# A change to a kernel

A Trainium2 kernel in Tile. Each change is traced through the code before it is run; then its result is given, and at the end why.

## The reference

~~~python
import math
import jax, jax.numpy as jnp
from jax import lax
import numpy as np
D_MODEL = 1024
BATCH = 1
SEQ = 2048
DEPTH = 1
GRID_W = 64
ROPE_THETA = 10000.0
Q_BLOCK = 128
EPS = 1e-6
MLA_HEADS = 8
Q_LORA = 384
KV_LORA = 256
MLA_NOPE = 64
MLA_ROPE = 32
MLA_V = 64
MLA_QK = MLA_NOPE + MLA_ROPE
GQA_HEADS = 8
GQA_KV_HEADS = 2
GQA_HD = 64
IN_SPLITS = (Q_LORA, KV_LORA, MLA_ROPE, GQA_HEADS * GQA_HD, GQA_KV_HEADS * GQA_HD, GQA_KV_HEADS * GQA_HD)
IN_WIDTH = sum(IN_SPLITS)
MLA_OUT = MLA_HEADS * MLA_V
GQA_OUT = GQA_HEADS * GQA_HD
MIX_WIDTH = MLA_OUT + GQA_OUT
D_FF = int(math.ceil((8 * D_MODEL / 3) / 256) * 256)
kernel_name = "hybrid_mla_gqa_axial_encoder_block"
def rmsnorm(x, g):
    xf = x.astype(jnp.float32)
    y = xf * lax.rsqrt(jnp.mean(xf * xf, axis=-1, keepdims=True) + EPS)
    return (y * g.astype(jnp.float32)).astype(x.dtype)
def axial_angles(rows, d_rot):
    d_ax = d_rot // 2
    inv = ROPE_THETA ** (-(jnp.arange(0, d_ax, 2, dtype=jnp.float32) / d_ax))
    row = jnp.repeat(jnp.arange(rows, dtype=jnp.float32), GRID_W)
    col = jnp.tile(jnp.arange(GRID_W, dtype=jnp.float32), rows)
    return row[:, None] * inv[None, :], col[:, None] * inv[None, :]
def rotate(x, ang):
    n = x.shape[-1] // 2
    c = jnp.cos(ang)[:, None, :].astype(x.dtype)
    s = jnp.sin(ang)[:, None, :].astype(x.dtype)
    x1, x2 = x[..., :n], x[..., n:]
    return jnp.concatenate([x1 * c - x2 * s, x1 * s + x2 * c], axis=-1)
def axial_rope(x, ang_r, ang_c):
    d_ax = x.shape[-1] // 2
    return jnp.concatenate([rotate(x[..., :d_ax], ang_r), rotate(x[..., d_ax:], ang_c)], axis=-1)
def blocked_attention(q, k, v, scale):
    B, S, H, D = q.shape
    Hk = k.shape[2]
    G = H // Hk
    Dv = v.shape[-1]
    nb = S // Q_BLOCK
    kf = k.astype(jnp.float32)
    vf = v.astype(jnp.float32)
    qb = q.reshape(B, nb, Q_BLOCK, Hk, G, D).transpose(1, 0, 3, 4, 2, 5)
    def one_block(qblk):
        s = jnp.einsum('bkgqd,bskd->bkgqs', qblk.astype(jnp.float32), kf) * scale
        p = jax.nn.softmax(s, axis=-1)
        return jnp.einsum('bkgqs,bskd->bkgqd', p, vf)
    o = lax.map(one_block, qb)
    o = o.transpose(1, 0, 4, 2, 3, 5).reshape(B, S, H * Dv)
    return o.astype(q.dtype)
def setup_inputs(seed: int = 0) -> dict:
    key = jax.random.key(seed)
    ks = jax.random.split(key, 20)
    L = DEPTH
    def w(k, shape, fan_in):
        return jax.random.normal(k, shape, jnp.float32) * (fan_in ** -0.5)
    def gain(k, n):
        return 1.0 + 0.02 * jax.random.normal(k, (L, n), jnp.float32)
    return {
        "x": jax.random.normal(ks[0], (BATCH, SEQ, D_MODEL), jnp.float32),
        "norm1_g": gain(ks[1], D_MODEL),
        "w_in": w(ks[2], (L, D_MODEL, IN_WIDTH), D_MODEL),
        "q_a_norm_g": gain(ks[3], Q_LORA),
        "w_q_b": w(ks[4], (L, Q_LORA, MLA_HEADS * MLA_QK), Q_LORA),
        "kv_a_norm_g": gain(ks[5], KV_LORA),
        "w_kv_b": w(ks[6], (L, KV_LORA, MLA_HEADS * (MLA_NOPE + MLA_V)), KV_LORA),
        "mla_q_norm_g": gain(ks[7], MLA_QK),
        "mla_k_norm_g": gain(ks[8], MLA_QK),
        "gqa_q_norm_g": gain(ks[9], GQA_HD),
        "gqa_k_norm_g": gain(ks[10], GQA_HD),
        "mla_out_norm_g": gain(ks[11], MLA_OUT),
        "gqa_out_norm_g": gain(ks[12], GQA_OUT),
        "w_o": w(ks[13], (L, MIX_WIDTH, D_MODEL), MIX_WIDTH),
        "norm2_g": gain(ks[14], D_MODEL),
        "w_gate": w(ks[15], (L, D_MODEL, D_FF), D_MODEL),
        "w_up": w(ks[16], (L, D_MODEL, D_FF), D_MODEL),
        "w_down": w(ks[17], (L, D_FF, D_MODEL), D_FF),
    }
def reference(x, norm1_g, w_in, q_a_norm_g, w_q_b, kv_a_norm_g, w_kv_b,
              mla_q_norm_g, mla_k_norm_g, gqa_q_norm_g, gqa_k_norm_g,
              mla_out_norm_g, gqa_out_norm_g, w_o, norm2_g, w_gate, w_up, w_down):
    B, S, _ = x.shape
    rows = S // GRID_W
    ang_r_mla, ang_c_mla = axial_angles(rows, MLA_ROPE)
    ang_r_gqa, ang_c_gqa = axial_angles(rows, GQA_HD)
    offsets = list(np.cumsum(IN_SPLITS)[:-1])
    for l in range(DEPTH):
        h = rmsnorm(x, norm1_g[l])
        p = h @ w_in[l]
        cq, ckv, kpe, gq, gk, gv = jnp.split(p, offsets, axis=-1)
        cq = rmsnorm(cq, q_a_norm_g[l])
        q_a = (cq @ w_q_b[l]).reshape(B, S, MLA_HEADS, MLA_QK)
        ckv = rmsnorm(ckv, kv_a_norm_g[l])
        kv = (ckv @ w_kv_b[l]).reshape(B, S, MLA_HEADS, MLA_NOPE + MLA_V)
        k_nope, v_a = kv[..., :MLA_NOPE], kv[..., MLA_NOPE:]
        k_pe = jnp.broadcast_to(kpe[:, :, None, :], (B, S, MLA_HEADS, MLA_ROPE))
        k_a = jnp.concatenate([k_nope, k_pe], axis=-1)
        q_a = rmsnorm(q_a, mla_q_norm_g[l])
        k_a = rmsnorm(k_a, mla_k_norm_g[l])
        q_a = jnp.concatenate([q_a[..., :MLA_NOPE], axial_rope(q_a[..., MLA_NOPE:], ang_r_mla, ang_c_mla)], axis=-1)
        k_a = jnp.concatenate([k_a[..., :MLA_NOPE], axial_rope(k_a[..., MLA_NOPE:], ang_r_mla, ang_c_mla)], axis=-1)
        o_a = blocked_attention(q_a, k_a, v_a, MLA_QK ** -0.5)
        q_b = rmsnorm(gq.reshape(B, S, GQA_HEADS, GQA_HD), gqa_q_norm_g[l])
        k_b = rmsnorm(gk.reshape(B, S, GQA_KV_HEADS, GQA_HD), gqa_k_norm_g[l])
        v_b = gv.reshape(B, S, GQA_KV_HEADS, GQA_HD)
        q_b = axial_rope(q_b, ang_r_gqa, ang_c_gqa)
        k_b = axial_rope(k_b, ang_r_gqa, ang_c_gqa)
        o_b = blocked_attention(q_b, k_b, v_b, GQA_HD ** -0.5)
        mixed = jnp.concatenate([rmsnorm(o_a, mla_out_norm_g[l]), rmsnorm(o_b, gqa_out_norm_g[l])], axis=-1)
        x = x + mixed @ w_o[l]
        h2 = rmsnorm(x, norm2_g[l])
        x = x + (jax.nn.silu(h2 @ w_gate[l]) * (h2 @ w_up[l])) @ w_down[l]
    return x
_drawn_inputs = setup_inputs
def setup_inputs(seed=0):
    import zlib
    import numpy as np
    out = dict(_drawn_inputs(seed))
    spreads = {}
    factors = {'q_a_norm_g': 5.767,
     'kv_a_norm_g': 2.945,
     'mla_q_norm_g': 5.577,
     'mla_k_norm_g': 4.836,
     'gqa_q_norm_g': 4.744,
     'gqa_k_norm_g': 4.756,
     'mla_out_norm_g': 5.149,
     'gqa_out_norm_g': 5.424,
     'norm2_g': 5.124}
    for name, (base, spread) in spreads.items():
        noise = np.random.default_rng([zlib.crc32(name.encode()), seed]).standard_normal(out[name].shape)
        drawn = base * np.exp(spread * noise) if base else spread * noise
        out[name] = __import__('jax').numpy.asarray(drawn.astype(out[name].dtype))
    for name, factor in factors.items():
        out[name] = (out[name] * factor).astype(out[name].dtype)
    return out
~~~

## The kernel

This version passes the check below. Parts that the changes do not touch are left out, as marked.

~~~python
import math
from contextlib import ExitStack
import numpy as np
import concourse.bass as bass
import concourse.tile as tile
from concourse import mybir
from concourse.masks import make_identity
from concourse._compat import with_exitstack
F32 = mybir.dt.float32
F32R = mybir.dt.float32r
BF16 = mybir.dt.bfloat16
AF = mybir.ActivationFunctionType
ALU = mybir.AluOpType
AX = mybir.AxisListType
PSUM = bass.MemoryType.PSUM
DRAM = bass.MemoryType.DRAM
P = 128
S = 2048
NT = S // P
D = 1024
KD = D // P
QL, KVL, ROPE, NOPE, QK, VD = 384, 256, 32, 64, 96, 64
H = 8
HD = 64
GKV = 2
FF = 2816
NF = FF // P
NP = NF // 2
EPS = 1e-6
GRID_W = 64
TAB = 2 * HD + 2 * ROPE
VW = 130
CH = 512
NCH = S // CH
def _bc(ap, axis, shape):
    return ap.unsqueeze(axis).to_broadcast(shape)
@with_exitstack
# ... lines 38 to 44 left out
):
# ... lines 46 to 49 left out
    w_gate, w_up, w_down = w_gate[0], w_up[0], w_down[0]
    dram = ctx.enter_context(tc.tile_pool(name="dram", bufs=1, space=DRAM))
    const = ctx.enter_context(tc.tile_pool(name="const", bufs=1))
    d_qh = dram.tile([H, QK, S], F32, name="d_qh")
    d_ql = dram.tile([H, QK, S], F32, name="d_ql")
    d_kh = dram.tile([H, QK, S], F32, name="d_kh")
    d_kl = dram.tile([H, QK, S], F32, name="d_kl")
    d_gqh = dram.tile([H, HD, S], F32, name="d_gqh")
    d_gql = dram.tile([H, HD, S], F32, name="d_gql")
    d_gkh = dram.tile([GKV, HD, S], F32, name="d_gkh")
    d_gkl = dram.tile([GKV, HD, S], F32, name="d_gkl")
    d_v = dram.tile([H + GKV, P, NT, VW], F32, name="d_v")
    d_one = dram.tile([1, S], F32, name="d_one")
    d_x1 = dram.tile([NT, P, D], F32, name="d_x1")
    d_h = dram.tile([NCH, P, KD, CH], F32, name="d_h")
    d_g = dram.tile([2, 4, NP, P, CH], F32, name="d_g")
    ident = const.tile([P, P], F32, name="ident")
# ... lines 67 to 69 left out
    BANKS = {"sc": 4, "mx": 2, "px": 1, "py": 1}
    TURN = ["sc", "mx", "px", "sc", "sc", "mx", "sc", "py"]
    turn = [0]
    def pst(tag=None):
        uid[0] += 1
        if "a" in pools:
            return pools["a"].tile([P, CH], F32, tag="pa", name=f"pa_{uid[0]}")
        if tag is None:
            tag = TURN[turn[0] % len(TURN)]
            turn[0] += 1
        return pools["b"].tile([P, CH], F32, tag=tag, name=f"{tag}_{uid[0]}", bufs=BANKS[tag])
    def store(dst, src):
        nc.sync.dma_start(dst, src.bitcast(F32))
    def fetch(dst, src):
        nc.sync.dma_start(dst.bitcast(F32), src)
    NG = 23
    C_QA, C_KVA, C_MO, C_GO, C_N2, C_Q, C_K, C_IN = 0, 3, 5, 9, 13, 21, 22, 23
    grow1 = const.tile([KD, P], F32, name="grow1")
    grow = const.tile([NG, P], F32, name="grow")
    gcol = const.tile([P, NG + KD], F32, name="gcol")
    grq = const.tile([P, ROPE], F32, name="grq")
    grk = const.tile([P, ROPE], F32, name="grk")
    ggq = const.tile([P, HD], F32, name="ggq")
    ggk = const.tile([P, HD], F32, name="ggk")
# ... lines 94 to 97 left out
    def load_gains():
        for g, c, n in ((q_a_norm_g, C_QA, 3), (kv_a_norm_g, C_KVA, 2), (mla_out_norm_g, C_MO, 4),
                        (gqa_out_norm_g, C_GO, 4), (norm2_g, C_N2, 8)):
            nc.sync.dma_start(grow[c:c + n, :], g.rearrange("o (k p) -> (o k) p", p=P))
        nc.sync.dma_start(grow[C_Q:C_Q + 1, 0:NOPE], mla_q_norm_g[:, 0:NOPE])
        nc.sync.dma_start(grow[C_K:C_K + 1, 0:NOPE], mla_k_norm_g[:, 0:NOPE])
        nc.sync.dma_start(grq, mla_q_norm_g[0, NOPE:QK].partition_broadcast(P))
        nc.sync.dma_start(grk, mla_k_norm_g[0, NOPE:QK].partition_broadcast(P))
    small = ctx.enter_context(tc.tile_pool(name="small", bufs=4))
    def rstd(dst, src, n):
        uid[0] += 1
        m = src.shape[-1]
        v = small.tile([P, 16], F32, tag="rv", name=f"rv_{uid[0]}")[:, 0:m]
        t = small.tile([P, 16], F32, tag="rt", name=f"rt_{uid[0]}")[:, 0:m]
        nc.vector.tensor_scalar(out=v, in0=src, scalar1=1.0 / n, scalar2=EPS,
                                op0=ALU.mult, op1=ALU.add)
        nc.scalar.activation(out=t, in_=v, func=AF.Sqrt)
        nc.vector.reciprocal(dst, t)
        nc.vector.tensor_tensor(out=v, in0=v, in1=dst, op=ALU.mult)
        nc.vector.scalar_tensor_tensor(out=t, in0=v, scalar=-0.5, in1=dst, op0=ALU.mult, op1=ALU.mult)
        nc.vector.scalar_tensor_tensor(out=dst, in0=t, scalar=1.5, in1=dst, op0=ALU.add, op1=ALU.mult)
    def split_w(hi, lo, raw, col):
        nc.scalar.activation(out=hi, in_=raw, func=AF.Copy, scale=gcol[:, col:col + 1])
        nc.vector.scalar_tensor_tensor(out=lo, in0=raw, scalar=gcol[:, col:col + 1], in1=hi,
                                       op0=ALU.mult, op1=ALU.subtract)
    def mm3(dst, ah, al, bh, bl, first, last):
        nc.tensor.matmul(dst, ah, bh, start=first, stop=False)
        nc.tensor.matmul(dst, ah, bl, start=False, stop=False)
        nc.tensor.matmul(dst, al, bh, start=False, stop=last)
    def transpose_split(hi, lo, src, n):
        for b0 in range(0, n, 4):
            m = min(4, n - b0)
            tp = pst()
            for j in range(m):
                nc.tensor.transpose(tp[:, j * P:(j + 1) * P], src[:, (b0 + j) * P:(b0 + j + 1) * P], ident)
            hv = hi[:, b0:b0 + m, :].rearrange("p a b -> p (a b)")
            lv = lo[:, b0:b0 + m, :].rearrange("p a b -> p (a b)")
            nc.scalar.copy(hv, tp[:, 0:m * P])
            nc.vector.tensor_tensor(out=lv, in0=tp[:, 0:m * P], in1=hv, op=ALU.subtract)
    a_in, a_rest, a_ps = ExitStack(), ExitStack(), ExitStack()
    awi = a_in.enter_context(tc.tile_pool(name="awi", bufs=1))
    aw = a_rest.enter_context(tc.tile_pool(name="aw", bufs=1, side="right"))
    a1 = a_rest.enter_context(tc.tile_pool(name="a1", bufs=1, side="right"))
    a2 = a_rest.enter_context(tc.tile_pool(name="a2", bufs=2, side="right"))
    pools["a"] = a_ps.enter_context(tc.tile_pool(name="pa", bufs=8, space=PSUM))
    def gain_cols(src, c, n):
        gps = pst()
        nc.tensor.transpose(gps[:, 0:n], src, ident[:n, :n])
        nc.vector.tensor_copy(gcol[:, c:c + n], gps[:, 0:n])
    WIN = 1440
    wih = [awi.tile([P, WIN], F32R, name=f"wih{k}") for k in range(KD)]
    wil = [awi.tile([P, WIN], F32R, name=f"wil{k}") for k in range(KD)]
    wqh = [aw.tile([P, H * QK], F32R, name=f"wqh{k}") for k in range(3)]
    wql = [aw.tile([P, H * QK], F32R, name=f"wql{k}") for k in range(3)]
    wkh = [aw.tile([P, H * P], F32R, name=f"wkh{k}") for k in range(2)]
    wkl = [aw.tile([P, H * P], F32R, name=f"wkl{k}") for k in range(2)]
    slots = (("stg", a2), ("qst0", a1), ("stg", a2), ("qst1", a1), ("kst0", a1), ("kst1", a1))
    slot = [0]
    def load_w(w, k, cuts, hi, lo, col):
        for c0, c1 in cuts:
            tag, pool = slots[slot[0] % len(slots)]
            slot[0] += 1
            raw = pool.tile([P, c1 - c0], F32, tag=tag, name=f"raw_{col}_{k}_{c0}")
            nc.sync.dma_start(raw, w[k * P:(k + 1) * P, c0:c1])
            split_w(hi[:, c0:c1], lo[:, c0:c1], raw, col)
    st = {}
    def a_load(t):
        d = st[t] = {}
        d["x"] = xt = a2.tile([P, D], F32, tag="x", name=f"x_{t}")
        nc.sync.dma_start(xt, x[t * P:(t + 1) * P, :])
    def a_tab(t):
        d = st[t]
        d["tab"] = tab = a2.tile([P, TAB], F32, tag="tab", name=f"tab_{t}")
        nc.sync.dma_start(tab, rope_tab[t * P:(t + 1) * P, :])
    def a_t1(t):
        d = st[t]
        d["ss"] = ss = a2.tile([P, 4], F32, tag="ss", name=f"ss_{t}", bufs=3)
        junk = a1.tile([P, D], F32, tag="junk", name=f"jx_{t}")
        nc.scalar.activation(out=junk, in_=d["x"], func=AF.Square, accum_out=ss[:, 0:1])
        d["xh"] = a1.tile([P, KD, P], F32R, tag="xh", name=f"xh_{t}")
        d["xl"] = a1.tile([P, KD, P], F32R, tag="xl", name=f"xl_{t}")
        transpose_split(d["xh"], d["xl"], d["x"], KD)
    P_GQA = (("pg", 672, 512), ("pv", 1184, 256))
    P_MLA = (("pc", 0, 384), ("pk", 384, 288))
    def a_p(t, chunks):
        d = st[t]
        ss = d["ss"]
        for nm, c0, n in chunks:
# ... lines 186 to 189 left out
            if nm == "pc":
                d["craw"] = craw = a2.tile([P, 672], F32, tag="craw", name=f"craw_{t}")
                nc.vector.tensor_copy(craw[:, 0:384], pt[:, 0:384])
                junk = a1.tile([P, D], F32, tag="junk", name=f"jc_{t}")
                nc.scalar.activation(out=junk[:, 0:QL], in_=pt[:, 0:QL], func=AF.Square,
                                     accum_out=ss[:, 1:2])
            elif nm == "pk":
                nc.vector.tensor_copy(craw[:, 384:672], pt[:, 0:288])
                junk = a1.tile([P, D], F32, tag="junk", name=f"jk_{t}")
# ... lines 199 to 202 left out
    def a_scal1(t):
        d = st[t]
        d["r"] = r = a2.tile([P, 8], F32, tag="r", name=f"r_{t}", bufs=3)
# ... lines 206 to 208 left out
        for nm, g in (("tq", ggq), ("tk", ggk)):
            d[nm] = tg = a2.tile([P, 2 * HD], F32, tag=nm, name=f"{nm}_{t}")
# ... lines 211 to 216 left out
    def a_scal2(t):
        d = st[t]
        ss, r = d["ss"], d["r"]
        nc.vector.tensor_scalar(out=r[:, 2:5], in0=ss[:, 1:4], scalar1=r[:, 1:2], scalar2=None,
                                op0=ALU.mult)
        rstd(r[:, 5:6], r[:, 2:3], QL)
        rstd(r[:, 6:7], r[:, 3:4], KVL)
        nc.vector.tensor_scalar(out=r[:, 5:7], in0=r[:, 5:7], scalar1=r[:, 0:1], scalar2=None,
                                op0=ALU.mult)
        d["r2"] = r2 = a2.tile([P, 2], F32, tag="r2", name=f"r2_{t}", bufs=3)
        nc.vector.tensor_tensor(out=r2, in0=r[:, 5:7], in1=r[:, 5:7], op=ALU.mult)
    def rope(dst, src, cc, sn, nh, dim, nm, eng=None):
        eng = eng or nc.gpsimd
        t1 = a1.tile([P, H, HD], F32, tag="t1", name=f"t1_{nm}")
        t2 = a1.tile([P, H, HD], F32, tag="t2", name=f"t2_{nm}")
        n = dim // 4
        shp = [P, nh, dim]
        eng.tensor_tensor(out=t1[:, 0:nh, 0:dim], in0=src, in1=_bc(cc, 1, shp), op=ALU.mult)
# ... lines 235 to 240 left out
        eng.tensor_tensor(out=dst, in0=t1[:, 0:nh, 0:dim], in1=t2[:, 0:nh, 0:dim], op=ALU.add)
    def head_sums(dst, src, nh, dim, nm):
        junk = a1.tile([P, D], F32, tag="junk", name=f"jh_{nm}")
        jv = junk[:, 0:nh * dim].rearrange("p (h d) -> p h d", d=dim)
        nc.scalar.activation(out=jv, in_=src, func=AF.Square)
        nc.vector.tensor_reduce(out=dst, in_=jv, axis=AX.X, op=ALU.add)
    def a_gqa(t, eng=None):
        d = st[t]
        r = d["r"]
        d["gqo"] = gqo = a1.tile([P, H, HD], F32, tag="gqo", name=f"gqo_{t}")
        d["gko"] = gko = a1.tile([P, GKV, HD], F32, tag="gko", name=f"gko_{t}")
        hs = a2.tile([P, H + GKV], F32, tag="hs", name=f"hs_{t}")
# ... lines 253 to 263 left out
        d["vst"] = vst = a2.tile([P, H + GKV, VW], F32R, tag="stg", name=f"vst_{t}")
# ... lines 265 to 271 left out
    def a_t3(t):
        d = st[t]
        d["ch"] = a1.tile([P, 5, P], F32R, tag="ch", name=f"ch_{t}")
        d["cl"] = a1.tile([P, 5, P], F32R, tag="cl", name=f"cl_{t}")
        transpose_split(d["ch"], d["cl"], d["craw"], 5)
    def a_qkv(t):
# ... lines 278 to 280 left out
        d["qo"] = qo = a1.tile([P, H, QK], F32, tag="qo", name=f"qo_{t}")
        d["ko"] = ko = a1.tile([P, H, QK], F32, tag="ko", name=f"ko_{t}")
        hs = a2.tile([P, 2, H], F32, tag="hm", name=f"hm_{t}")
        rn = a2.tile([P, 2, H], F32, tag="rn", name=f"rn_{t}")
        kp = a2.tile([P, 1, ROPE], F32, tag="kp", name=f"kp_{t}")
# ... lines 286 to 334 left out
    def a_t4m(t, which="qk"):
        d = st.pop(t) if which[-1] == "k" else st[t]
        tok = slice(t * P, (t + 1) * P)
        for nm, src, col, dh, dl in (("q", d["qo"], C_Q, d_qh, d_ql), ("k", d["ko"], C_K, d_kh, d_kl)):
            if nm not in which:
                continue
            hi = a1.tile([QK, H, P], F32R, tag=f"{nm}st0", name=f"{nm}sh_{t}")
            lo = a1.tile([QK, H, P], F32R, tag=f"{nm}st1", name=f"{nm}sl_{t}")
# ... lines 343 to 354 left out
    def a_t4g(t):
        d = st[t]
        tok = slice(t * P, (t + 1) * P)
        hi = a1.tile([P, 5, P], F32R, tag="gst0", name=f"gsh_{t}")
        lo = a1.tile([P, 5, P], F32R, tag="gst1", name=f"gsl_{t}")
# ... lines 360 to 386 left out
    one = a1.tile([1, D], F32, tag="junk", name="one")
# ... lines 388 to 420 left out
    op = c_stack.enter_context(tc.tile_pool(name="op", reuse_waits="tile", bufs=2))
    bs = b_stack.enter_context(tc.tile_pool(name="bs", reuse_waits="tile", bufs=2))
    UN = NT // 2
    QHB, QLB = 3, 2
    EXB, PHB, PLB = 3, 5, 6
    AHEAD = 24
    EARLY = 12
    HEADAT = 12
    GQA = dict(
        S=-1.6, E=-0.05, C=0.6, B=1.2, Cq=0.85, Bp=1.9, A=1.4, M=1.7, R=0.65, Sh=1.6, Sc=1.9, px=5.45,
        py=7.45, X=0.6, Y=0.75, Z=0.7, T=3.6, D=1.49,
# ... lines 432 to 434 left out
    MLA = dict(
        S=-1.75, E=-0.05, C=0.7, B=1.4, Cq=0.8, Bp=1.4, A=1.35, M=-4.1, R=0.5, Sh=1.6, Sc=1.2, px=5.9,
        py=7.35, X=1.0, Y=1.1, Z=0.75, T=3.85, D=2.1,
# ... lines 438 to 440 left out
    ORDER = list(range(H, 2 * H)) + list(range(H))
    CHUNKS = len(ORDER) * NCH
    TOTAL = CHUNKS * NT
    WOAT = (TOTAL - 60, TOTAL - 40, TOTAL + 2, TOTAL + 4)
    heads, shared, late, late_v = {}, {}, [], []
    def load_head(n):
# ... lines 447 to 449 left out
        if h < H:
            hd["kh"] = kh = op.tile([QK + 1, S], F32R, tag="op0", name=f"kh_{h}")
            hd["kl"] = kl = op.tile([QK, S], F32R, tag="op1", name=f"kl_{h}")
# ... lines 453 to 455 left out
        else:
# ... lines 457 to 461 left out
            else:
                hd["kk"] = kk = op.tile([P, S], F32R, tag="op0", name=f"kk_{h}")
                hd["k1"] = k1 = op.tile([HD + 1, S], F32R, tag="op1", name=f"k1_{h}")
# ... lines 465 to 475 left out
        if one is not None:
            fetch(one, d_one)
            hd["v"] = v = op.tile([P, NT, VW], F32R, tag="opv", name=f"v_{h}")
# ... lines 479 to 485 left out
    def load_q(u, lo):
        n, c = divmod(u, NCH)
        h = ORDER[n]
        cs = slice(c * CH, (c + 1) * CH)
        if lo:
            ql = bs.tile([QK, CH], F32R, tag="ql", name=f"ql_{u}", bufs=QLB)
# ... lines 492 to 496 left out
        else:
            qh = bs.tile([P, CH], F32R, tag="qh", name=f"qh_{u}", bufs=QHB)
# ... lines 499 to 506 left out
    def mla(u):
        return heads_mla[u // NCH]
    heads_mla = [h < H for h in ORDER]
    def pace(u):
        return MLA if mla(u) else GQA
    def row_sum(i):
        return i % UN in pace(i // UN)["sums"]
    def block(m):
        u, r = divmod(m, NT)
        return (u, r % 4, r // 4) if u == 0 else (u, r // 4, r % 4)
    def max_mm(m):
        u, qt, kc = block(m)
        hd = heads[u // NCH]
        if m % NT == 0:
            cms[u] = (bs.tile([P, 4, 4], F32, tag="cm", name=f"cm_{u}"),
                      bs.tile([P, 4], F32, tag="cx", name=f"cx_{u}"))
# ... lines 523 to 527 left out
            nc.tensor.matmul(pm, qh[0:QK, qt_], hd["kh"][0:QK, ks], start=True, stop=True)
        else:
            nc.tensor.matmul(pm, qh[:, qt_], hd["kk"][:, ks], start=True, stop=True)
    def max_reduce(m):
        u, qt, kc = block(m)
        cm, cx = cms[u]
        nc.vector.tensor_reduce(out=cm[:, qt, kc:kc + 1], in_=pms.pop(m), axis=AX.X, op=ALU.max)
        if kc == 3:
            nc.vector.tensor_reduce(out=cx[:, qt:qt + 1], in_=cm[:, qt, :], axis=AX.X, op=ALU.max)
    def shift_mm(u):
        pcs[u] = pc = pst("mx")
        nc.tensor.transpose(pc[0:4, 0:P], cms.pop(u)[1], ident)
    def shift_row(u):
        cr = bs.tile([4, P], F32R, tag="cr", name=f"cr_{u}")
        nc.scalar.activation(out=cr, in_=pcs.pop(u)[0:4, 0:P], func=AF.Copy, scale=-1.0)
        dst = qs[u, 0][QK:QK + 1, :] if mla(u) else qs[u, 1][HD:HD + 1, :]
        nc.scalar.dma_start(dst.bitcast(F32).rearrange("o (a b) -> o a b", a=4), cr.bitcast(F32))
# ... lines 545 to 551 left out
            nc.tensor.matmul(ps, hd["kh"][0:QK, ks], ql, start=True, stop=False)
            nc.tensor.matmul(ps, hd["kl"][:, ks], qh[0:QK, :], start=False, stop=False)
            nc.tensor.matmul(ps, hd["kh"][:, ks], qh[0:QK + 1, :], start=False, stop=True)
# ... lines 555 to 557 left out
    def expo(g):
        i, e = divmod(g, 2)
        out = scs[g]
        if row_sum(i):
            if e == 0:
                exs[i] = bw.tile([P, 2, CH], F32, tag="ex", name=f"ex_{i}", bufs=EXB)
            out = exs[i][:, e]
        nc.scalar.activation(out=out, in_=scs.pop(g) if row_sum(i) else out, func=AF.Exp,
                             scale=(QK if mla(g // NT) else HD) ** -0.5)
    def part(tiles, tag, i, bufs):
        if i not in tiles:
            tiles[i] = bw.tile([P, 2, CH], F32R, tag=tag, name=f"{tag}_{i}", bufs=bufs)
        return tiles[i]
    def high(g):
        i, e = divmod(g, 2)
        nc.scalar.copy(part(phs, "ph", i, PHB)[:, e], scs[g])
    def low(g):
        i, e = divmod(g, 2)
        nc.vector.tensor_tensor(out=part(pls, "pl", i, PLB)[:, e], in0=scs.pop(g), in1=phs[i][:, e],
                                op=ALU.subtract)
    def high_unit(i):
        nc.scalar.copy(part(phs, "ph", i, PHB), exs[i])
    def low_unit(i):
        nc.gpsimd.tensor_tensor(out=part(pls, "pl", i, PLB), in0=exs.pop(i), in1=phs[i], op=ALU.subtract)
    def add(i):
# ... lines 583 to 589 left out
        else:
            acc = bw.tile([P, 2, CH], F32, tag="acc", name=f"acc_{u}")
# ... lines 592 to 596 left out
    def pv_high(g):
        u, kt = divmod(g, NT)
        if kt == 0:
            pxs[u] = pst("px")
        v = heads[u // NCH]["v"]
        nc.tensor.matmul(pxs[u], v[:, kt, 0:P], phs[g // 2][:, g % 2], start=kt == 0, stop=kt == NT - 1)
    def pv_low(g):
        u, kt = divmod(g, NT)
        i, e = divmod(g, 2)
        if kt == 0:
            pys[u] = pst("py")
        v, py = heads[u // NCH]["v"], pys[u][0:VD + 1, :]
        if row_sum(i):
            nc.tensor.matmul(py, tail1, phs[i][:, e], start=False, stop=False)
        nc.tensor.matmul(py, v[:, kt, VD:P + 1], pls[i][:, e], start=kt == 0, stop=kt == NT - 1)
        if e == 1:
            phs.pop(i)
            pls.pop(i)
    def out_copy(u):
        nc.scalar.copy(xs_[u % 2][0:VD, :], pxs[u][VD:P, :])
    def out_x(u):
        xs = xs_[u % 2]
        nc.vector.tensor_tensor(out=xs[0:VD, :], in0=pxs.pop(u)[0:VD, :], in1=xs[0:VD, :], op=ALU.add)
    def out_y(u):
        o65s[u] = o65 = bw.tile([VD + 1, CH], F32, tag="o65", name=f"o65_{u}")
        nc.vector.tensor_tensor(out=o65, in0=pys.pop(u)[0:VD + 1, :], in1=xs_[u % 2], op=ALU.add)
    def out_mm(u):
        o65 = o65s.pop(u)
        acc = accs.pop(u)[0]
        pts[u] = pt = pst("mx")
        pv = pt.rearrange("p (a b) -> p a b", b=P)
        for j in range(4):
            js = slice(j * P, (j + 1) * P)
            nc.tensor.transpose(pv[:, j, 0:VD + 1], o65[:, js], ident[0:VD + 1, 0:VD + 1])
            nc.tensor.matmul(pv[:, j, VD + 2:VD + 3], acc[:, 0, js], ones, start=True, stop=True)
    def out_div(u):
        n, c = divmod(u, NCH)
        col = heads[n]["col"]
        pv = pts.pop(u).rearrange("p (a b) -> p a b", b=P)
        rd = bw.tile([P, 4, 1], F32, tag="rd", name=f"rd_{u}")
        nc.vector.tensor_copy(rd, pv[:, :, VD + 2:VD + 3])
        nc.vector.tensor_tensor(out=rd, in0=pv[:, :, VD:VD + 1], in1=rd, op=ALU.add)
        nc.vector.reciprocal(rd, rd)
        nc.vector.tensor_tensor(out=o_sb[c][:, :, col:col + VD], in0=pv[:, :, 0:VD],
                                in1=rd.to_broadcast([P, 4, VD]), op=ALU.mult)
    wo = []
    raws = {}
    def load_wo(k):
        raws[k] = raw = (bw if k < 4 else cw).tile([P, D], F32, tag="ex" if k < 4 else "raw", name=f"wr_{k}",
                                                   bufs=EXB if k < 4 else 3)
        nc.sync.dma_start(raw, w_o[k * P:(k + 1) * P, :])
    def split_wo(k):
        wt = (op if k < 4 else gp).tile([P, 2, D], F32R, tag=f"op{k % 2}", name=f"wo_{k}")
        wo.append(wt)
        split_w(wt[:, 0], wt[:, 1], raws.pop(k), C_MO + k)
    cst = {}
    def c_mix(t):
        d = cst[t] = {}
        ms = op.tile([P, 2, KD, P], F32R, tag="opv", name=f"ms_{t}")
        d["mh"], d["ml"] = ms[:, 0], ms[:, 1]
        transpose_split(d["mh"], d["ml"], o_sb[t // 4][:, t % 4, :], KD)
# ... lines 658 to 666 left out
    for dst, src in late + late_v:
# ... lines 668 to 674 left out
    pools["b"] = ctx.enter_context(tc.tile_pool(name="pb", reuse_waits="tile", bufs=1, space=PSUM))
    a_t4m(t)
    a_rest.close()
    os_ = ctx.enter_context(tc.tile_pool(name="os", reuse_waits="tile", bufs=4, side="right"))
    o_sb = [os_.tile([P, 4, D], F32, tag="o", name=f"o_{c}") for c in range(NCH)]
    b0 = b_stack.enter_context(tc.tile_pool(name="b0", reuse_waits="tile", bufs=1))
    bw = b_stack.enter_context(tc.tile_pool(name="bw", reuse_waits="tile", bufs=2))
    ones = b0.tile([P, 1], F32, name="ones")
    nc.gpsimd.memset(ones, 1.0)
    tail1 = b0.tile([P, VD + 1], F32R, name="tail1")
    nc.gpsimd.memset(tail1[:, 0:VD].bitcast(F32), 0.0)
    nc.gpsimd.memset(tail1[:, VD:VD + 1].bitcast(F32), 1.0)
    xs_ = [b0.tile([VD + 1, CH], F32, name=f"xs{i}") for i in range(2)]
# ... lines 688 to 690 left out
    def at(key, fn, *args):
        key = max(key, latest.get(fn, key))
        latest[fn] = key
        ops.append((key, len(ops), fn, args))
        return key
# ... lines 696 to 738 left out
        for _, _, fn, args in ops:
# ... lines 740 to 742 left out
    gp = c_stack.enter_context(tc.tile_pool(name="gp", reuse_waits="tile", bufs=2))
    fw = ctx.enter_context(tc.tile_pool(name="fw", reuse_waits="tile", bufs=2, side="right"))
    cw = c_stack.enter_context(tc.tile_pool(name="cw", reuse_waits="tile", bufs=2))
    for k in range(4, KD):
        load_wo(k)
        split_wo(k)
    with tc.tile_pool(name="c1", reuse_waits="tile", bufs=1) as c1:
        gn2 = c1.tile([P, D], F32, name="gn2")
        nc.sync.dma_start(gn2, norm2_g[0].partition_broadcast(P))
        def c_stat(t):
            d = cst[t]
            o = o_sb[t // 4][:, t % 4, :]
            d["ss"] = ss = c1.tile([P, 4], F32, tag="css", name=f"css_{t}", bufs=4)
            junk = c1.tile([P, CH], F32, tag="cj", name=f"cj_{t}")
            for g in range(2):
                nc.scalar.activation(out=junk, in_=o[:, g * CH:(g + 1) * CH], func=AF.Square,
                                     accum_out=ss[:, g:g + 1])
            rstd(ss[:, 0:2], ss[:, 0:2], CH)
            d["x1"] = c1.tile([P, D], F32, tag="x1", name=f"x1_{t}", bufs=2)
            nc.sync.dma_start(d["x1"], x[t * P:(t + 1) * P, :])
        def c_proj(t):
            d = cst[t]
            x1, ss = d["x1"], d["ss"]
            for g in range(2):
                for n in range(2):
                    cs = slice(n * CH, (n + 1) * CH)
                    pt = pst()
                    for k in range(4 * g, 4 * g + 4):
                        mm3(pt, d["mh"][:, k, :], d["ml"][:, k, :], wo[k][:, 0, cs], wo[k][:, 1, cs],
                            k == 4 * g, k == 4 * g + 3)
                    nc.vector.scalar_tensor_tensor(out=x1[:, cs], in0=pt, scalar=ss[:, g:g + 1], in1=x1[:, cs],
                                                   op0=ALU.mult, op1=ALU.add)
            nc.sync.dma_start(d_x1[t], x1)
            h2 = o_sb[t // 4][:, t % 4, :]
            nc.scalar.activation(out=h2, in_=x1, func=AF.Square, accum_out=ss[:, 2:3])
            rstd(ss[:, 3:4], ss[:, 2:3], D)
            nc.vector.scalar_tensor_tensor(out=h2, in0=x1, scalar=ss[:, 3:4], in1=gn2,
                                           op0=ALU.mult, op1=ALU.mult)
            d["h2"] = h2
        def c_h2(t):
            d = cst.pop(t)
            hs = c1.tile([P, KD, P], F32, tag="hs", name=f"hs_{t}", bufs=2)
            for b0 in (0, 4):
                tp = pst()
                for j in range(4):
                    nc.tensor.transpose(tp[:, j * P:(j + 1) * P], d["h2"][:, (b0 + j) * P:(b0 + j + 1) * P], ident)
                nc.scalar.copy(hs[:, b0:b0 + 4, :].rearrange("p a b -> p (a b)"), tp)
            b, o = divmod(t * P, CH)
            nc.sync.dma_start(d_h[b, :, :, o:o + P], hs)
        c_stat(0)
        for t in range(NT):
# ... lines 794 to 797 left out
            if t > 0:
                c_h2(t - 1)
        c_h2(NT - 1)
    c_stack.close()
    SEVEN = {
        1: (((0, 1), (3, 1)), ((0, 1), (3, 1)), ((0, 1), (3, 1))),
        2: (((2, 1), (3, 1)), ((0, 1),), ((2, 1), (3, -1))),
        3: (((0, 1),), ((1, 1), (3, -1)), ((1, 1), (3, 1))),
        4: (((3, 1),), ((2, 1), (0, -1)), ((0, 1), (2, 1))),
        5: (((0, 1), (1, 1)), ((3, 1),), ((0, -1), (1, 1))),
        6: (((2, 1), (0, -1)), ((0, 1), (1, 1)), ((3, 1),)),
        7: (((1, 1), (3, -1)), ((2, 1), (3, 1)), ((0, 1),)),
    }
    HK = KD // 2
    def operand(hi, lo, terms, get, nm):
        src = get(terms[0][0])
        if len(terms) == 2:
            acc = fw.tile([P, CH], F32, tag="as", name=f"as_{nm}")
            av = acc if len(src.shape) == 2 else acc.rearrange("p (a b) -> p a b", b=src.shape[-1])
            nc.gpsimd.tensor_tensor(out=av, in0=src, in1=get(terms[1][0]),
                                    op=ALU.add if terms[1][1] > 0 else ALU.subtract)
            src = av
        nc.scalar.copy(hi, src)
        nc.vector.tensor_tensor(out=lo, in0=src, in1=hi, op=ALU.subtract)
    def small_operand(shape, terms, get, nm):
        hi = fw.tile(shape, F32R, tag="ah", name=f"ah_{nm}", bufs=5)
        lo = fw.tile(shape, F32R, tag="al", name=f"al_{nm}", bufs=5)
        operand(hi, lo, terms, get, nm)
        return hi, lo
    ORDER7 = (2, 5, 3, 4, 1, 6, 7)
    with tc.tile_pool(name="gu", reuse_waits="tile", bufs=1) as gu:
        hraw, bop = {}, {}
        def load_h(T):
            for kh in range(2):
                hraw[T, kh] = hr = os_.tile([P, HK, 2, CH], F32, tag="o", name=f"hr_{T}_{kh}")
                for th in range(2):
                    nc.sync.dma_start(hr[:, :, th, :], d_h[2 * T + th, :, kh * HK:(kh + 1) * HK, :])
        def tokens_operand(T, i):
            if T == 0:
                if i in ORDER7[5:]:
                    b = os_.tile([P, 2, HK, CH], F32R, tag="o", name=f"b{i}")
                    bop[i] = b[:, 0], b[:, 1]
                else:
                    bop[i] = tuple(gu.tile([P, HK, CH], F32R, name=f"b{i}{e}") for e in "hl")
            hi, lo = bop[i]
            for q in range(HK):
                operand(hi[:, q, :], lo[:, q, :], SEVEN[i][1],
                        lambda blk: hraw[T, blk // 2][:, q, blk % 2, :], f"b{T}_{i}_{q}")
        raws, cs = {}, {}
        def load_gu(j, nm, T):
            w = w_gate if nm == "g" else w_up
            raws[nm] = raw = fw.tile([P, 2, KD, P], F32, tag="raw", name=f"r{nm}_{T}_{j}")
            for fh in range(2):
                f = j + fh * NP
                nc.sync.dma_start(raw[:, fh], w[:, f * P:(f + 1) * P].rearrange("(k p) c -> p k c", p=P))
        def product(T, j, nm, i):
            raw = raws[nm]
            ah, al = small_operand([P, HK, P], SEVEN[i][0],
                                   lambda blk: raw[:, blk // 2, (blk % 2) * HK:(blk % 2 + 1) * HK, :],
                                   f"{nm}{T}_{j}_{i}")
            bh, bl = bop[i]
            pt = pst()
            for q in range(HK):
                mm3(pt, ah[:, q, :], al[:, q, :], bh[:, q, :], bl[:, q, :], q == 0, q == HK - 1)
            for blk, sign in SEVEN[i][2]:
                c = cs.get((nm, blk))
                if c is None:
                    cs[nm, blk] = c = gu.tile([P, CH], F32, tag="c", name=f"c{nm}_{T}_{j}_{blk}", bufs=12)
                    nc.scalar.activation(out=c, in_=pt, func=AF.Copy, scale=float(sign))
                else:
                    nc.vector.tensor_tensor(out=c, in0=c, in1=pt, op=ALU.add if sign > 0 else ALU.subtract)
        def finish(T, j):
            for blk in (1, 2, 3, 0):
                g, u = cs.pop(("g", blk)), cs.pop(("u", blk))
                nc.scalar.activation(out=g, in_=g, func=AF.Silu)
                nc.gpsimd.tensor_tensor(out=u, in0=u, in1=g, op=ALU.mult)
                nc.sync.dma_start(d_g[T, blk, j], u)
        load_h(0)
        for T in range(2):
            for j in range(NP):
                first, last = j == 0, j == NP - 1
                for nm in "gu":
                    load_gu(j, nm, T)
                if first or last:
                    for i in ORDER7:
                        if first and T == 0:
                            tokens_operand(0, i)
                        for nm in "gu":
                            product(T, j, nm, i)
                        if last and T == 0:
                            if i == ORDER7[0]:
                                load_h(1)
                            tokens_operand(1, i)
                else:
                    for nm in "gu":
                        for i in ORDER7:
                            product(T, j, nm, i)
                finish(T, j)
    with tc.tile_pool(name="dg", reuse_waits="tile", bufs=NP) as dg:
        for T in range(2):
            xc = [os_.tile([P, 4, D], F32, tag="o", name=f"xc_{T}_{th}") for th in range(2)]
            for th in range(2):
                for j in range(4):
                    nc.sync.dma_start(xc[th][:, j, :], d_x1[8 * T + 4 * th + j])
            gb = {}
            def g_block(blk, k):
                if (blk, k) not in gb:
                    gb[blk, k] = g = dg.tile([P, CH], F32, tag=f"g{blk}", name=f"g_{T}_{blk}_{k}")
                    nc.sync.dma_start(g, d_g[T, (0, 2, 1, 3)[blk], k])
                return gb[blk, k]
            order = (3, 5, 2, 6, 7, 1, 4) if T == 0 else (3, 5, 2, 4, 1, 6, 7)
            left = {blk: sum(blk == b for i in order for b, _ in SEVEN[i][2]) for blk in range(4)}
            for i in order:
                acc = [pst() for _ in range(4)]
                for k in range(NP):
                    wd = {}
                    def w_block(blk):
                        fh, dh = divmod(blk, 2)
                        wd[blk] = w = dg.tile([P, CH], F32, tag="rawd", name=f"wd_{T}_{i}_{k}_{blk}", bufs=6)
                        f = k + fh * NP
                        nc.sync.dma_start(w, w_down[f * P:(f + 1) * P, dh * CH:(dh + 1) * CH])
                        return w
                    bh, bl = small_operand([P, CH], SEVEN[i][1], w_block, f"w{T}_{i}_{k}")
                    ah, al = small_operand([P, CH], SEVEN[i][0], lambda blk: g_block(blk, k), f"t{T}_{i}_{k}")
# ... lines 922 to 933 left out
def _rope_table():
    def angles(d_rot):
        d_ax = d_rot // 2
        inv = np.float32(10000.0) ** (-(np.arange(0, d_ax, 2, dtype=np.float32) / np.float32(d_ax)))
        rows = S // GRID_W
        row = np.repeat(np.arange(rows, dtype=np.float32), GRID_W)
        col = np.tile(np.arange(GRID_W, dtype=np.float32), rows)
        return [row[:, None] * inv[None, :], col[:, None] * inv[None, :]]
    parts = []
# ... lines 943 to 948 left out
    return np.ascontiguousarray(np.concatenate(parts, axis=1).astype(np.float32))
_INS = ["x", "norm1_g", "w_in", "q_a_norm_g", "w_q_b", "kv_a_norm_g", "w_kv_b",
        "mla_q_norm_g", "mla_k_norm_g", "gqa_q_norm_g", "gqa_k_norm_g",
        "mla_out_norm_g", "gqa_out_norm_g", "w_o", "norm2_g", "w_gate", "w_up", "w_down"]
_OUTS = [((1, S, D), "float32")]
def kernel(**inputs):
# ... lines 955 to 959 left out
    for name, a in feeds:
        arrays[f"in_{name}_dram"] = a
        args.append(nc.dram_tensor(f"in_{name}_dram", a.shape, mybir.dt.from_np(a.dtype), kind="ExternalInput").ap())
    for i, (shape, dtype) in enumerate(_OUTS):
        dt = mybir.dt.from_np(np.dtype(dtype))
        args.append(nc.dram_tensor(f"out_{i}_dram", shape, dt, kind="ExternalOutput").ap())
# ... lines 966 to 970 left out
~~~

## The check

Each version is built for the chip and then run in the instruction-level simulator with its race detector on. The run must end, and the outputs must be finite and agree with the reference within bounds. A version can fail by a data race, a semaphore race, a deadlock, NaN or inf, wrong values, a read of memory that it has not written, or a refusal by the build. The simulator fills memory that was never written with NaN and refuses most reads of bytes that still belong to an earlier tile. Tile gives a tile its slot at its first write; tiles of one tag take their slots in the order in which the code first writes them, while other ready work may be reordered; a deadlock over slots is found when the kernel is built. The race detector takes semaphore waits and drains, with what follows from them, as order. Queue order serves between TensorE's matmuls and transposes, except in the row-tile case below; on another engine it does not order a compute instruction's write after an earlier compute instruction's read, whatever the distance. It also counts as data races, when nothing orders them, two engines on one PSUM bank and 32-partition quadrant, reads included; two matmuls from different row tiles of one tiling mode into one bank and quadrant; and two Pool instructions in which different Q7 cores both read or both write the same 16 partitions, the cores being counted from each operand's start partition. A wait on an engine's compute instruction covers its earlier compute instructions. Most reads of SBUF or PSUM bytes last written under another tensor's name are refused, padding included.

## Change 1, to the kernel above

~~~diff
--- before.py
+++ after.py
@@ -62,7 +62,9 @@
     d_one = dram.tile([1, S], F32, name="d_one")
     d_x1 = dram.tile([NT, P, D], F32, name="d_x1")
     d_h = dram.tile([NCH, P, KD, CH], F32, name="d_h")
-    d_g = dram.tile([2, 4, NP, P, CH], F32, name="d_g")
+    d_s = dram.tile([2, 7, P, KD // 2, CH], F32, name="d_s")
+    d_a = dram.tile([2, 7, NP, P, CH], F32, name="d_a")
+    d_w = dram.tile([7, NP, P, CH], F32, name="d_w")
     ident = const.tile([P, P], F32, name="ident")
     make_identity(nc, ident)
     uid = [0]
@@ -741,6 +743,35 @@
     c_mix(0)
     b_stack.close()
     gp = c_stack.enter_context(tc.tile_pool(name="gp", reuse_waits="tile", bufs=2))
+    SEVEN = {
+        1: (((0, 1), (3, 1)), ((0, 1), (3, 1)), ((0, 1), (3, 1))),
+        2: (((2, 1), (3, 1)), ((0, 1),), ((2, 1), (3, -1))),
+        3: (((0, 1),), ((1, 1), (3, -1)), ((1, 1), (3, 1))),
+        4: (((3, 1),), ((2, 1), (0, -1)), ((0, 1), (2, 1))),
+        5: (((0, 1), (1, 1)), ((3, 1),), ((0, -1), (1, 1))),
+        6: (((2, 1), (0, -1)), ((0, 1), (1, 1)), ((3, 1),)),
+        7: (((1, 1), (3, -1)), ((2, 1), (3, 1)), ((0, 1),)),
+    }
+    HK = KD // 2
+    ORDER7 = (2, 5, 3, 4, 1, 6, 7)
+    SUMS = [i for i in ORDER7 if len(SEVEN[i][1]) == 2]
+    def block_sum(eng, out, terms, get):
+        eng.tensor_tensor(out=out, in0=get(terms[0][0]), in1=get(terms[1][0]),
+                          op=ALU.add if terms[1][1] > 0 else ALU.subtract)
+    def split(hi, lo, src):
+        nc.scalar.copy(hi, src)
+        nc.vector.tensor_tensor(out=lo, in0=src, in1=hi, op=ALU.subtract)
+    hraw = {}
+    def load_h(T):
+        for kh in range(2):
+            hraw[T, kh] = hr = os_.tile([P, HK, 2, CH], F32, tag="o", name=f"hr_{T}_{kh}")
+            for th in range(2):
+                nc.sync.dma_start(hr[:, :, th, :], d_h[2 * T + th, :, kh * HK:(kh + 1) * HK, :])
+    def token_sum(T, i):
+        for q in range(HK):
+            acc = fw.tile([P, CH], F32, tag="as", name=f"as_{T}_{i}_{q}")
+            block_sum(nc.gpsimd, acc, SEVEN[i][1], lambda blk: hraw[T, blk // 2][:, q, blk % 2, :])
+            nc.sync.dma_start(d_s[T, i - 1, :, q, :], acc)
     fw = ctx.enter_context(tc.tile_pool(name="fw", reuse_waits="tile", bufs=2, side="right"))
     cw = c_stack.enter_context(tc.tile_pool(name="cw", reuse_waits="tile", bufs=2))
     for k in range(4, KD):
@@ -781,7 +812,7 @@
             d["h2"] = h2
         def c_h2(t):
             d = cst.pop(t)
-            hs = c1.tile([P, KD, P], F32, tag="hs", name=f"hs_{t}", bufs=2)
+            hs = fw.tile([P, KD, P], F32, tag="hs", name=f"hs_{t}", bufs=1)
             for b0 in (0, 4):
                 tp = pst()
                 for j in range(4):
@@ -797,41 +828,13 @@
             c_proj(t)
             if t > 0:
                 c_h2(t - 1)
-        c_h2(NT - 1)
+            if t == NT // 2:
+                load_h(0)
+            elif t > NT // 2 and t - NT // 2 - 1 < len(SUMS):
+                token_sum(0, SUMS[t - NT // 2 - 1])
     c_stack.close()
-    SEVEN = {
-        1: (((0, 1), (3, 1)), ((0, 1), (3, 1)), ((0, 1), (3, 1))),
-        2: (((2, 1), (3, 1)), ((0, 1),), ((2, 1), (3, -1))),
-        3: (((0, 1),), ((1, 1), (3, -1)), ((1, 1), (3, 1))),
-        4: (((3, 1),), ((2, 1), (0, -1)), ((0, 1), (2, 1))),
-        5: (((0, 1), (1, 1)), ((3, 1),), ((0, -1), (1, 1))),
-        6: (((2, 1), (0, -1)), ((0, 1), (1, 1)), ((3, 1),)),
-        7: (((1, 1), (3, -1)), ((2, 1), (3, 1)), ((0, 1),)),
-    }
-    HK = KD // 2
-    def operand(hi, lo, terms, get, nm):
-        src = get(terms[0][0])
-        if len(terms) == 2:
-            acc = fw.tile([P, CH], F32, tag="as", name=f"as_{nm}")
-            av = acc if len(src.shape) == 2 else acc.rearrange("p (a b) -> p a b", b=src.shape[-1])
-            nc.gpsimd.tensor_tensor(out=av, in0=src, in1=get(terms[1][0]),
-                                    op=ALU.add if terms[1][1] > 0 else ALU.subtract)
-            src = av
-        nc.scalar.copy(hi, src)
-        nc.vector.tensor_tensor(out=lo, in0=src, in1=hi, op=ALU.subtract)
-    def small_operand(shape, terms, get, nm):
-        hi = fw.tile(shape, F32R, tag="ah", name=f"ah_{nm}", bufs=5)
-        lo = fw.tile(shape, F32R, tag="al", name=f"al_{nm}", bufs=5)
-        operand(hi, lo, terms, get, nm)
-        return hi, lo
-    ORDER7 = (2, 5, 3, 4, 1, 6, 7)
     with tc.tile_pool(name="gu", reuse_waits="tile", bufs=1) as gu:
-        hraw, bop = {}, {}
-        def load_h(T):
-            for kh in range(2):
-                hraw[T, kh] = hr = os_.tile([P, HK, 2, CH], F32, tag="o", name=f"hr_{T}_{kh}")
-                for th in range(2):
-                    nc.sync.dma_start(hr[:, :, th, :], d_h[2 * T + th, :, kh * HK:(kh + 1) * HK, :])
+        bop, raws, cs = {}, {}, {}
         def tokens_operand(T, i):
             if T == 0:
                 if i in ORDER7[5:]:
@@ -840,10 +843,14 @@
                 else:
                     bop[i] = tuple(gu.tile([P, HK, CH], F32R, name=f"b{i}{e}") for e in "hl")
             hi, lo = bop[i]
+            st_ = os_.tile([P, HK, CH], F32, tag="o", name=f"hs_{T}_{i}")
+            if i in SUMS:
+                nc.sync.dma_start(st_, d_s[T, i - 1])
+            else:
+                kh, th = divmod(SEVEN[i][1][0][0], 2)
+                nc.sync.dma_start(st_, d_h[2 * T + th, :, kh * HK:(kh + 1) * HK, :])
             for q in range(HK):
-                operand(hi[:, q, :], lo[:, q, :], SEVEN[i][1],
-                        lambda blk: hraw[T, blk // 2][:, q, blk % 2, :], f"b{T}_{i}_{q}")
-        raws, cs = {}, {}
+                split(hi[:, q, :], lo[:, q, :], st_[:, q, :])
         def load_gu(j, nm, T):
             w = w_gate if nm == "g" else w_up
             raws[nm] = raw = fw.tile([P, 2, KD, P], F32, tag="raw", name=f"r{nm}_{T}_{j}")
@@ -851,10 +858,16 @@
                 f = j + fh * NP
                 nc.sync.dma_start(raw[:, fh], w[:, f * P:(f + 1) * P].rearrange("(k p) c -> p k c", p=P))
         def product(T, j, nm, i):
-            raw = raws[nm]
-            ah, al = small_operand([P, HK, P], SEVEN[i][0],
-                                   lambda blk: raw[:, blk // 2, (blk % 2) * HK:(blk % 2 + 1) * HK, :],
-                                   f"{nm}{T}_{j}_{i}")
+            raw, terms = raws[nm], SEVEN[i][0]
+            def block(blk):
+                return raw[:, blk // 2, (blk % 2) * HK:(blk % 2 + 1) * HK, :]
+            ah = fw.tile([P, HK, P], F32R, tag="ah", name=f"ah_{nm}{T}_{j}_{i}", bufs=5)
+            al = fw.tile([P, HK, P], F32R, tag="al", name=f"al_{nm}{T}_{j}_{i}", bufs=5)
+            src = block(terms[0][0])
+            if len(terms) == 2:
+                src = fw.tile([P, HK, P], F32, tag="as", name=f"as_{nm}{T}_{j}_{i}")
+                block_sum(nc.gpsimd if nm == "g" else nc.vector, src, terms, block)
+            split(ah, al, src)
             bh, bl = bop[i]
             pt = pst()
             for q in range(HK):
@@ -862,17 +875,33 @@
             for blk, sign in SEVEN[i][2]:
                 c = cs.get((nm, blk))
                 if c is None:
-                    cs[nm, blk] = c = gu.tile([P, CH], F32, tag="c", name=f"c{nm}_{T}_{j}_{blk}", bufs=12)
+                    cs[nm, blk] = c = gu.tile([P, CH], F32, tag="c", name=f"c{nm}_{T}_{j}_{blk}", bufs=14)
                     nc.scalar.activation(out=c, in_=pt, func=AF.Copy, scale=float(sign))
                 else:
                     nc.vector.tensor_tensor(out=c, in0=c, in1=pt, op=ALU.add if sign > 0 else ALU.subtract)
         def finish(T, j):
+            act = {}
             for blk in (1, 2, 3, 0):
                 g, u = cs.pop(("g", blk)), cs.pop(("u", blk))
                 nc.scalar.activation(out=g, in_=g, func=AF.Silu)
-                nc.gpsimd.tensor_tensor(out=u, in0=u, in1=g, op=ALU.mult)
-                nc.sync.dma_start(d_g[T, blk, j], u)
-        load_h(0)
+                nc.vector.tensor_tensor(out=u, in0=u, in1=g, op=ALU.mult)
+                act[(0, 2, 1, 3)[blk]] = u
+            for i in (5, 2, 6, 7, 1, 3, 4):
+                terms = SEVEN[i][0]
+                acc = act[terms[0][0]]
+                if len(terms) == 2:
+                    acc = gu.tile([P, CH], F32, tag="c", name=f"ga_{T}_{j}_{i}", bufs=14)
+                    block_sum(nc.vector, acc, terms, lambda blk: act[blk])
+                nc.sync.dma_start(d_a[T, i - 1, j], acc)
+        def down_sums(k):
+            wv = os_.tile([P, 4, CH], F32, tag="o", name=f"wv_{k}")
+            for fh in range(2):
+                f = k + fh * NP
+                nc.sync.dma_start(wv[:, 2 * fh:2 * fh + 2, :].rearrange("p a b -> p (a b)"), w_down[f * P:(f + 1) * P, :])
+            for i in SUMS:
+                acc = fw.tile([P, CH], F32, tag="as", name=f"ws_{k}_{i}")
+                block_sum(nc.gpsimd, acc, SEVEN[i][1], lambda blk: wv[:, blk, :])
+                nc.sync.dma_start(d_w[i - 1, k], acc)
         for T in range(2):
             for j in range(NP):
                 first, last = j == 0, j == NP - 1
@@ -885,40 +914,47 @@
                         for nm in "gu":
                             product(T, j, nm, i)
                         if last and T == 0:
-                            if i == ORDER7[0]:
-                                load_h(1)
                             tokens_operand(1, i)
+                    if first and T == 0:
+                        c_h2(NT - 1)
                 else:
-                    for nm in "gu":
-                        for i in ORDER7:
-                            product(T, j, nm, i)
+                    if T == 0 and j == 1:
+                        load_h(1)
+                    for n, i in enumerate(ORDER7):
+                        product(T, j, "g", i)
+                        if T == 0 and j == 1 and i in SUMS:
+                            token_sum(1, i)
+                    if j > 1 and 8 * T + j - 2 < NP:
+                        down_sums(8 * T + j - 2)
+                    for i in ORDER7:
+                        product(T, j, "u", i)
                 finish(T, j)
-    with tc.tile_pool(name="dg", reuse_waits="tile", bufs=NP) as dg:
+    with tc.tile_pool(name="dg", reuse_waits="tile", bufs=6) as dg:
         for T in range(2):
             xc = [os_.tile([P, 4, D], F32, tag="o", name=f"xc_{T}_{th}") for th in range(2)]
             for th in range(2):
                 for j in range(4):
                     nc.sync.dma_start(xc[th][:, j, :], d_x1[8 * T + 4 * th + j])
-            gb = {}
-            def g_block(blk, k):
-                if (blk, k) not in gb:
-                    gb[blk, k] = g = dg.tile([P, CH], F32, tag=f"g{blk}", name=f"g_{T}_{blk}_{k}")
-                    nc.sync.dma_start(g, d_g[T, (0, 2, 1, 3)[blk], k])
-                return gb[blk, k]
-            order = (3, 5, 2, 6, 7, 1, 4) if T == 0 else (3, 5, 2, 4, 1, 6, 7)
-            left = {blk: sum(blk == b for i in order for b, _ in SEVEN[i][2]) for blk in range(4)}
-            for i in order:
+            left = {blk: sum(blk == b for i in ORDER7 for b, _ in SEVEN[i][2]) for blk in range(4)}
+            for i in ORDER7:
                 acc = [pst() for _ in range(4)]
                 for k in range(NP):
-                    wd = {}
-                    def w_block(blk):
-                        fh, dh = divmod(blk, 2)
-                        wd[blk] = w = dg.tile([P, CH], F32, tag="rawd", name=f"wd_{T}_{i}_{k}_{blk}", bufs=6)
-                        f = k + fh * NP
-                        nc.sync.dma_start(w, w_down[f * P:(f + 1) * P, dh * CH:(dh + 1) * CH])
-                        return w
-                    bh, bl = small_operand([P, CH], SEVEN[i][1], w_block, f"w{T}_{i}_{k}")
-                    ah, al = small_operand([P, CH], SEVEN[i][0], lambda blk: g_block(blk, k), f"t{T}_{i}_{k}")
+                    parts = []
+                    for e in "wt":
+                        raw = dg.tile([P, CH], F32, tag=f"raw{e}", name=f"r{e}_{T}_{i}_{k}")
+                        if e == "t":
+                            nc.sync.dma_start(raw, d_a[T, i - 1, k])
+                        elif i in SUMS:
+                            nc.sync.dma_start(raw, d_w[i - 1, k])
+                        else:
+                            fh, dh = divmod(SEVEN[i][1][0][0], 2)
+                            f = k + fh * NP
+                            nc.sync.dma_start(raw, w_down[f * P:(f + 1) * P, dh * CH:(dh + 1) * CH])
+                        hi = dg.tile([P, CH], F32R, tag=f"{e}h", name=f"{e}h_{T}_{i}_{k}")
+                        lo = dg.tile([P, CH], F32R, tag=f"{e}l", name=f"{e}l_{T}_{i}_{k}")
+                        split(hi, lo, raw)
+                        parts += [hi, lo]
+                    bh, bl, ah, al = parts
                     for j in range(4):
                         js = slice(j * P, (j + 1) * P)
                         mm3(acc[j], ah[:, js], al[:, js], bh, bl, k == 0, k == NP - 1)
~~~

### Trace

Step 1. Hunks in order.
- DRAM: `d_g` goes; `d_s` [2,7,P,4,CH], `d_a` [2,7,NP,P,CH] and `d_w` [7,NP,P,CH] arrive.
- `SEVEN`, `HK`, `ORDER7`, `load_h` move up; `SUMS`, `block_sum`, `split`, `token_sum` are new (`fw` tag "as", `os_` tag "o").
- `c_h2`: `hs` moves from `c1` (2 bufs) to `fw` (1 buf).
- Projection loop: `load_h(0)` at t=8, token sums from t=9; `c_h2(NT-1)` leaves the loop's end.
- `tokens_operand` loads `st_`, tag "o", from `d_s` or `d_h`.
- `product`: own "as" tile, Pool for g and Vector for u. Tag "c" has 14 bufs.
- `finish` writes `d_a`; `down_sums` writes `d_w`.
- Gate/up loop: `c_h2(15)` after the first seven products, `load_h(1)` at j=1, `down_sums` from j=2.
- Down phase: `dg` with six tags of 6 bufs, reading `d_a`, `d_w`, `w_down`.

Step 2. Early `load_h(0)`. It reads `d_h[0]` and `d_h[1]`, tokens 0 to 1023, which are t=0..7. At t=8 the loop has just called `c_h2(t - 1)`, so the last of these stores, `d_h[1, :, :, 384:512]`, precedes it in code. `hr_0_0` and `hr_0_1` are 4·2·512·4 = 16 KiB and take slots of tag "o". All four hold `o_sb`; `o_sb[0]` (t 0..3) and `o_sb[1]` (t 4..7) have their last printed read in `c_h2(3)` and `c_h2(7)`. Both can be released. The loop's lines 794 to 797 are left out; but for `c_proj(t)` in the diff, their calls are unseen.

Step 3. Token sums. Pairs of terms at index 1 exist for i = 3, 4, 1, 6, 7, so `SUMS` has five entries and t=9..13 cover them. For i=3, q=0: in0 is `hraw[0,0][:,0,1,:]`, in1 `hraw[0,1][:,0,1,:]`, subtract, [P,512] each, out [P,512]. The lambda's q is used inside the same trip. All operands are SBUF starting at partition 0, so Pool may take them. Each sum is stored in `d_s[0, i-1, :, q, :]`.

Step 4. Does every read of `d_s` find data? `tokens_operand(0, i)` reads `d_s[0,i-1]` only if `i in SUMS`, after t=13. For i=2 it takes blk 0, giving kh=0, th=0; for i=5 blk 3, kh=1, th=1. The old `hraw[T, blk // 2][:, q, blk % 2, :]` selected those same quarters. For T=1, `token_sum(1, i)` at j=1 writes all five, and the reads come at j=10. Covered.

Step 5. Is slot "o" exhausted while `o_sb[3]` waits for the late `c_h2(15)`? First writes run hr00, hr01, hs_2, hs_5, hs_3, hs_4, hs_1, hs_6, b6, hs_7, b7. `o_sb[3]` holds one slot until after the seven products. Three remain: `hs_0_2` can take `o_sb[2]`'s, free after `c_h2(11)`, and the hr slots free after the sums. At the tightest point live tiles are `o_sb[3]`, b6, `hs_0_7`, b7: four of four. b7's first write, the `split` copy, needs `hs_0_6` gone, whose readers are the splits into b6, already earlier. There is no cycle, given allocation from free slots; a fixed rotation would place `hs_0_5` on `o_sb[3]`'s slot, but nothing printed imposes rotation.

Step 6. `c_h2(15)` after `c_stack.close()`. It reads `d["h2"]`, a slice of `o_sb[3]` in `os_`, which is still open; `ident` is const; `hs` is in `fw`; `pst()` uses `pools["b"]`. No closed pool is touched. That is why `hs` moved. Its store goes to `d_h[3, :, :, 384:512]`, ahead of `load_h(1)` at j=1, which reads `d_h[2]` and `d_h[3]`. The j=0 operands read only `d_h[0]` and `d_h[1]`.

Step 7. Later "o" use. At j=1: b6, b7, hr10, hr11, four. From j=2: one `wv` at a time (8 KiB in a 16 KiB slot) once the hr tiles release. At j=10: `hs_1_i` in the two free slots. `bop[i]` is rewritten only after `product(0,10,nm,i)` for both names, as the loop order shows. The `xc` tiles follow.

Step 8. `down_sums` range. T=0: j=2..9 gives k=0..7. T=1: j=2,3,4 gives k=8,9,10; j=5 gives 11, refused by `< NP`. All 11 are written. `wv[:, 2*fh+dh]` matches `fh, dh = divmod(blk, 2)`.

Step 9. `finish` mapping. Formerly block b came from `d_g[T,(0,2,1,3)[b]]`. Now `act[(0,2,1,3)[blk]] = u`; the permutation is its own inverse, so act[1] is blk 2 and act[2] is blk 1. Same values. The list (5,2,6,7,1,3,4) covers all seven i, so every `d_a[T,i-1,j]` is written.

Step 10. Tag "c": eight result tiles plus five `ga` tiles (i = 5,2,6,7,1) make 13 of 14. The next j's second tile waits for a g tile, whose last reader is the multiply in `finish`, which needs no later slot. No deadlock. "as" has 2 bufs; each is read by the splits or a store issued before the third is written.

Step 11. Space. Gate/up phase: `gu` 80 + 28, `fw` 16 + 20 + 4 + 4, `os_` 64, total 216 KiB plus constants. That exceeds 208 KiB, but the passing code's projection phase held `os_` 64, `fw` 40, `op` 48.25, `gp` 32, `cw` 12 and `c1` 22 (plus `css`) = 218.25 KiB plus the same constants. So the builder's limit here (set in left-out lines of `kernel`) is above 216 plus constants. The new projection phase has `fw` 44 and `c1` 14, 214.25. `dg` is 6·6·2 = 72, formerly 100. All fit.

Step 12. PSUM. `TURN` has sc four times, mx twice, px and py once, equal to `BANKS`, so the tiles of any eight consecutive `pst()` calls can be live together in distinct banks whatever the offset. Four `acc` tiles per product in the down phase are safe, and the tiles of `c_h2(15)` fall after the products' in order.

Step 13. Down phase. `parts` is [wh, wl, th, tl], unpacked to `bh, bl, ah, al`: weights moving, activations stationary, as before. hi and lo are F32R written by Scalar and Vector; the raws are F32 from F32 DRAM. `left` counts from `ORDER7`, the same multiset. The consumer lines 922 to 933 are left out and cannot be checked against the removed `order`.

Step 14. Ordering between engines. The Trainium skill's DMA page says a DMA reading what an earlier one wrote must wait on its completion semaphore. The new DRAM tiles come from the Tile pool `dram` and are accessed by index, so their write-then-read pairs are tracked dependencies. New Vector sums read and write only SBUF from partition 0.

Step 15. No fault emerged. The riskiest new access is the late `c_h2(NT - 1)` holding `o_sb[3]` while b6, b7 and `st_` share the other slots; it closes at exactly four live tiles of `bufs=4`. The forecast is a pass, with residual doubt about slot choice and unseen lines.

Verdict before the run: it passes the check (chance of passing: 82 in 100).

### Result

The version passed the check.

## Why change 1 passed

A near version produced NaN or inf:

~~~text
NonfiniteError: d_w_74 has 65536 nan elements, 100%
~~~

From that version to this one:

~~~diff
--- before.py
+++ after.py
@@ -925,6 +925,6 @@
                         if T == 0 and j == 1 and i in SUMS:
                             token_sum(1, i)
-                    if j > 1 and 9 * T + j - 2 < NP:
-                        down_sums(9 * T + j - 2 - T)
+                    if j > 1 and 8 * T + j - 2 < NP:
+                        down_sums(8 * T + j - 2)
                     for i in ORDER7:
                         product(T, j, "u", i)
~~~

The down phase reads `d_w[i - 1, k]` for every k from 0 to 10 when `i in SUMS`, so `down_sums` must run for all 11 values. That call stands only in the `else` branch, which covers j = 1..9. With `8 * T + j - 2 < NP`, T=0 gives k = 0..7 at j = 2..9, and T=1 gives k = 8, 9, 10 at j = 2, 3, 4. At j = 5 the value is 11 and the guard stops it. Guard and argument are the same expression, so none is lost.

The near version guarded with `9 * T + j - 2` but passed `9 * T + j - 2 - T`. For T=1 the argument is still 8 at j=2 and 9 at j=3, but at j=4 the guard sees 11 and skips k=10. The five blocks `d_w[i - 1, 10]` were never written. The message's 65536 NaN elements are one [128, 512] block, 100% of it. By the loop order the first such read is likely i=3, k=10 of T=0, after i=2 and i=5, which read `w_down` directly; the message names only `d_w_74`.

The deciding rule comes from the check's statement: memory never written is filled with NaN. The coverage comes from the code.

On a chip. No chip run of this version is shown, and a pass in the simulator leaves that open.

The trace in hindsight. The forecast was right. Step 8 decided it: it counts k=0..7, then 8, 9, 10, and concludes "All 11 are written", which recounts correctly.

Step 7 is false in "one `wv` at a time": b6 and b7 hold two of the four "o" slots, so two `wv` tiles can coexist.

Step 11 guessed that left-out lines of `kernel` set the space limit, but its conclusion rests on the 218.25 KiB of the passing code; its sums recount. Step 5 left slot choice open. The pass settles that this build found space and no slot deadlock. Step 13 left the accumulating lines unchecked; the pass shows their values are within the bounds. Step 15 ranked the late `c_h2(NT - 1)` as riskiest, while the near run broke at the coverage of `d_w`.

To carry over. When precomputed blocks are spread over the trips of another loop, list every index that the call receives under its guard and compare that list with the indices read later, above all where guard and argument are separate expressions.
